# A change to a kernel

A Trainium2 kernel in raw Bass. Each change is traced through the code before it is run; then its result is given, and at the end why.

## The inputs

From the reference program:

~~~python
D_MODEL = 1024
BATCH = 1
SEQ = 1024
DEPTH = 1
PLE_DIM = 256
BLOCK = 128
EPS = 1e-6
ROPE_THETA = 10000.0
RET_HEADS = 4
RET_DK = 128
RET_DV = 128
RET_QKW = RET_HEADS * RET_DK
RET_VW = RET_HEADS * RET_DV
SGU_GROUPS = 4
SGU_GROUP_CH = 128
SGU_WIDTH = SGU_GROUPS * SGU_GROUP_CH
ATT_HEADS = 8
ATT_KV_HEADS = 2
ATT_DH = 64
ATT_GROUP = ATT_HEADS // ATT_KV_HEADS
ATT_QW = ATT_HEADS * ATT_DH
ATT_KVW = ATT_KV_HEADS * ATT_DH
WINDOW = 128
NEG_INF = -1e30
PEER_HEADS = 8
PEER_KEYS = 128
PEER_EXPERTS = PEER_KEYS * PEER_KEYS
PEER_QDIM = 256
PEER_TOPK = 16
IN_WIDTHS = (RET_QKW, RET_QKW, RET_VW, RET_VW,
             SGU_WIDTH, SGU_WIDTH,
             ATT_QW, ATT_KVW, ATT_KVW,
             D_MODEL, D_MODEL, D_MODEL)
D_IN = sum(IN_WIDTHS)
kernel_name = 'hybrid_retention_sgu_swa_peer_encoder'
_drawn_inputs = setup_inputs
def setup_inputs(seed: int = 0) -> dict:
    key = jax.random.key(seed)
    ks = jax.random.split(key, 26)
    nrm = lambda k, shp, sc: jax.random.normal(k, shp, jnp.float32) * sc
    gain = lambda k, shp: 1.0 + 0.05 * jax.random.normal(k, shp, jnp.float32)
    base_decay = jnp.log(2.0 ** (5.0 + jnp.arange(RET_HEADS, dtype=jnp.float32)) - 1.0)
    return {
        'x': nrm(ks[0], (BATCH, SEQ, D_MODEL), 1.0),
        'p': nrm(ks[1], (DEPTH, BATCH, SEQ, PLE_DIM), 1.0),
        'norm_mix': gain(ks[2], (DEPTH, D_MODEL)),
        'w_in': nrm(ks[3], (DEPTH, D_MODEL, D_IN), D_MODEL ** -0.5),
        'ret_decay': base_decay[None, None, :] + nrm(ks[4], (DEPTH, 2, RET_HEADS), 0.1),
        'ret_norm': gain(ks[5], (DEPTH, RET_VW)),
        'sgu_ln_g': gain(ks[6], (DEPTH, SGU_WIDTH)),
        'sgu_ln_b': nrm(ks[7], (DEPTH, SGU_WIDTH), 0.05),
        'sgu_w': nrm(ks[8], (DEPTH, SGU_GROUPS, BLOCK, BLOCK), BLOCK ** -0.5),
        'sgu_b': 1.0 + nrm(ks[9], (DEPTH, SGU_GROUPS, BLOCK), 0.1),
        'att_q_norm': gain(ks[10], (DEPTH, ATT_DH)),
        'att_k_norm': gain(ks[11], (DEPTH, ATT_DH)),
        'att_sink': nrm(ks[12], (DEPTH, ATT_HEADS), 0.5),
        'w_proj_ret': nrm(ks[13], (DEPTH, RET_VW, D_MODEL), RET_VW ** -0.5),
        'w_proj_sgu': nrm(ks[14], (DEPTH, SGU_WIDTH, D_MODEL), SGU_WIDTH ** -0.5),
        'w_proj_att': nrm(ks[15], (DEPTH, ATT_QW, D_MODEL), ATT_QW ** -0.5),
        'w_out': nrm(ks[16], (DEPTH, D_MODEL, D_MODEL), D_MODEL ** -0.5),
        'norm_ffn': gain(ks[17], (DEPTH, D_MODEL)),
        'peer_wq': nrm(ks[18], (DEPTH, D_MODEL, PEER_HEADS * PEER_QDIM), D_MODEL ** -0.5),
        'peer_keys': nrm(ks[19], (DEPTH, PEER_HEADS, 2, PEER_KEYS, PEER_QDIM // 2), (PEER_QDIM // 2) ** -0.5),
        'peer_u': nrm(ks[20], (DEPTH, PEER_EXPERTS, D_MODEL), D_MODEL ** -0.5),
        'peer_v': nrm(ks[21], (DEPTH, PEER_EXPERTS, D_MODEL), PEER_HEADS ** -0.5),
        'norm_ple': gain(ks[22], (DEPTH, D_MODEL)),
        'ple_gate': nrm(ks[23], (DEPTH, D_MODEL, D_MODEL), D_MODEL ** -0.5),
        'ple_proj': nrm(ks[24], (DEPTH, PLE_DIM, D_MODEL), PLE_DIM ** -0.5),
    }
def setup_inputs(seed=0):
    import zlib
    import numpy as np
    out = dict(_drawn_inputs(seed))
    spreads = {}
    factors = {'att_q_norm': 6.827, 'att_k_norm': 6.717, 'att_sink': 8.0, 'norm_ple': 6.931}
    for name, (base, spread) in spreads.items():
        noise = np.random.default_rng([zlib.crc32(name.encode()), seed]).standard_normal(out[name].shape)
        drawn = base * np.exp(spread * noise) if base else spread * noise
        out[name] = __import__('jax').numpy.asarray(drawn.astype(out[name].dtype))
    for name, factor in factors.items():
        out[name] = (out[name] * factor).astype(out[name].dtype)
    return out
~~~

## The kernel

This version passes the check below. Parts that the changes do not touch are left out, as marked.

~~~python
from contextlib import ExitStack
import numpy as np
import concourse.bass as bass
from concourse import mybir
from concourse.alu_op_type import AluOpType as ALU
F32 = mybir.dt.float32
BF16 = mybir.dt.bfloat16
U32 = mybir.dt.uint32
ACT = mybir.ActivationFunctionType
AX = mybir.AxisListType
P = 128
S, D = 1024, 1024
T = S // P
DC = D // P
# ... lines 15 to 19 left out
AH, AKV, AD = 8, 2, 64
AW, AKW = AH * AD, AKV * AD
WIN = 3 * P
NEG = -1e30
PH, PK, PC, TOPK = 8, 128, 128, 16
NSEL = PH * TOPK
CAND = TOPK * TOPK
PLE = 256
HB = 512
KEPT = 3
# ... lines 30 to 36 stand in the diff
    def new(self, nc, name):
        self.taken.append((name, nc.alloc_semaphore(name)))
        return self.taken[-1][1]
    def prime(self, nc):
        for name, semaphore in self.taken:
            if not name.rstrip("0123456789").endswith(("_in", "_step")):
                nc.gpsimd.sem_inc(semaphore, FIRST)
# ... lines 44 to 48 left out
class Order:
    def __init__(self, eng, sem):
        self.eng, self.sem, self.n = eng, sem, 0
    def __call__(self, ins):
        ins.then_inc(self.sem, 1)
        self.n += 1
        self.eng.wait_ge(self.sem, self.n)
    def hold(self):
        self.eng.sem_inc(self.sem, 1)
        self.n += 1
    def turn(self):
        self.hold()
        self.eng.sem_clear(self.sem)
        self.n = 0
def ring(eng, ins, sem, value):
    ins.then_inc(sem, 1)
    eng.wait_ge(sem, value + FIRST)
# ... lines 66 to 69 left out
def matmuls(pe, out, pairs):
    for n, (lhsT, rhs) in enumerate(pairs):
        last = pe.matmul(out, lhsT, rhs, start=(n == 0), stop=(n == len(pairs) - 1))
    return last
# ... lines 74 to 83 left out
class Decays:
    def __init__(self, A, R, sem, sb):
        K = 2 * RH
        self.R, self.K = R, K
        self.Z = {n: sem(n) for n in ("params_in", "lg_ready", "logs_done", "exponents_ready", "exp_done")}
# ... lines 89 to 97 left out
    def loaded(self, eng):
        eng.wait_ge(self.Z["params_in"], 16 * len(self.loads))
# ... lines 100 to 134 left out
def keys_stage(nc, A, R, X):
    NW = 2 * RW + 2 * AKW
    with ExitStack() as ctx:
        sem = lambda n: R["semaphores"].new(nc, "k_" + n)
        sb = lambda n, s: ctx.enter_context(nc.sbuf_tensor("k_" + n, s, F32))
        pb = lambda n, s: ctx.enter_context(nc.psum_tensor("k_" + n, s, F32))
# ... lines 141 to 153 left out
        wk_in, wv_in, wa_in, wp_in, gain_in, x_in, tab_in, pt_in = (sem(n) for n in ("wk_in", "wv_in", "wa_in", "wp_in", "gain_in", "x_in", "tab_in", "pt_in"))
        next_w_in, xnt_out, v_out, kt_out, pp_out = (sem(n) for n in ("next_w_in", "xnt_out", "v_out", "kt_out", "pp_out"))
        Z = {n: sem(n) for n in ("rms_ready square_ready xs_ready xt_done xnt_ready k_done v_done a_done pp_done pp_ready v_ready va_ready k_ready kt_done "
                                 "kt_ready kf_ready kb_ready f_done b_done b_saved f_state ksq_ready kss_ready krms_ready ka_ready kat_done kat_ready "
                                 "eps_ready zeroed dve_step").split()}
        decays = Decays(A, R, sem, sb)
        R["semaphores"].prime(nc)
        block = ctx.enter_context(nc.Block())
        def tiles(eng, tile):
# ... lines 163 to 166 left out
        def _(sp):
            def tile(t, more):
                if more:
                    sp.wait_ge(Z["xs_ready"], t + 1 + FIRST)
                    sp.dma_start(x[:], A["x"][t + 1]).then_inc(x_in, 16)
                sp.wait_ge(Z["xnt_ready"], t + 1 + FIRST)
                sp.dma_start(X["xnt"][t], xnt[:]).then_inc(xnt_out, 16)
                sp.wait_ge(Z["v_ready"], t + 1 + FIRST)
                sp.dma_start(X["v"][t], v[:]).then_inc(v_out, 16)
                sp.wait_ge(Z["pp_ready"], t + 1 + FIRST)
                sp.dma_start(X["pp"][t], pp[:]).then_inc(pp_out, 16)
                if more:
                    sp.dma_start(pt[:], A["p_t"][t + 1]).then_inc(pt_in, 16)
                sp.wait_ge(Z["kt_ready"], t + 1 + FIRST)
                sp.dma_start(X["kt"][t], kt[:]).then_inc(kt_out, 16)
                sp.dma_start(R["w_branches"][:, t, :], A["w_branches_kept"][t]).then_inc(next_w_in, 16)
                if more:
                    sp.wait_ge(Z["ka_ready"], t + 1 + FIRST)
                    sp.dma_start(tab[:], A["rotary"][t + 1]).then_inc(tab_in, 16)
            sp.dma_start(x[:], A["x"][0]).then_inc(x_in, 16)
            decays.load(sp)
            sp.dma_start(w[:, :, 0:RW], A["w_keys"][:, :, 0:RW]).then_inc(wk_in, 16)
            sp.dma_start(w[:, :, RW:2 * RW], A["w_keys"][:, :, RW:2 * RW]).then_inc(wv_in, 16)
            sp.dma_start(tab[:], A["rotary"][0]).then_inc(tab_in, 16)
            sp.dma_start(pt[:], A["p_t"][0]).then_inc(pt_in, 16)
            sp.dma_start(wp[:], A["ple_proj"]).then_inc(wp_in, 16)
            sp.dma_start(w[:, :, 2 * RW:NW], A["w_keys"][:, :, 2 * RW:NW]).then_inc(wa_in, 16)
            sp.dma_start(gain[:], A["att_k_norm"].partition_broadcast(P)).then_inc(gain_in, 16)
# ... lines 195 to 235 left out
        def _(dve):
# ... lines 237 to 288 left out
            dve.wait_ge(gain_in, 16)
            tiles(dve, tile)
        @block.tensor
        def _(pe):
# ... lines 293 to 298 left out
            def tile(t, more):
# ... lines 300 to 309 left out
                for half in range(2):
                    hs = slice(half * HB, (half + 1) * HB)
# ... lines 312 to 328 left out
                for h in range(RH):
                    hs = slice(h * P, (h + 1) * P)
# ... lines 331 to 334 left out
                for h in range(RH):
                    hs = slice(h * P, (h + 1) * P)
# ... lines 337 to 344 left out
def branches_stage(nc, A, R, X):
    Q_A, Q_R, V_S, U_S, G_R = (n * HB for n in range(5))
    with ExitStack() as ctx:
        sem = lambda n: R["semaphores"].new(nc, "b_" + n)
        sb = lambda n, s: ctx.enter_context(nc.sbuf_tensor("b_" + n, s, F32))
        pb = lambda n: ctx.enter_context(nc.psum_tensor("b_" + n, [P, HB], F32))
# ... lines 351 to 368 left out
        par_in, tab_in, kt_in, v_in, mask_in, yt_out = (sem(n) for n in ("par_in", "tab_in", "kt_in", "v_in", "mask_in", "yt_out"))
        xnt_in, w_in, gates_in = sem("xnt_in"), sem("w_in"), sem("gates_in")
# ... lines 371 to 375 left out
        Z = {n: sem(n) for n in names}
# ... lines 377 to 380 left out
        def tiles(eng, tile):
# ... lines 382 to 385 left out
        def _(sp):
            def load(t):
                sp.wait_ge(Z["gr_done"], t + FIRST)
                sp.dma_start(xnt[:], X["xnt"][t].rearrange("p (c n) -> p c n", c=DC)).then_inc(xnt_in, 16)
                sp.wait_ge(Z["qr_ready"], t + FIRST)
                sp.wait_ge(Z["qa_ready"], t + FIRST)
                sp.dma_start(tab[:], A["rotary"][t]).then_inc(tab_in, 16)
                sp.wait_ge(Z["st_done"], t + FIRST)
                sp.dma_start(kt[:], X["kt"][t]).then_inc(kt_in, 16)
                sp.wait_ge(Z["inner_done"], t + FIRST)
                sp.dma_start(v[:], X["v"][t]).then_inc(v_in, 16)
                sp.wait_ge(Z["masked"], t * AH + FIRST)
                sp.dma_start(mask[:], A["window_mask"][t]).then_inc(mask_in, 16)
            def store(t):
# ... lines 400 to 402 left out
                sp.dma_start(X["yt"][t], yt[:]).then_inc(yt_out, 16)
# ... lines 404 to 406 left out
            sp.dma_start(w_last[:], A["w_branches_last"]).then_inc(w_in, 16)
            sp.dma_start(R["ring"][:], A["w_late"][0:2].rearrange("n p c -> p n c")).then_inc(gates_in, 16)
# ... lines 409 to 417 left out
        def _(pe):
            tr = lambda out, x: [pe.transpose(out[:, c * P:(c + 1) * P], x[:, c * P:(c + 1) * P], R["ident"][:]) for c in range(4)][-1]
            def cut(column, out, done):
                late = column // HB >= KEPT
# ... lines 422 to 424 left out
                matmuls(pe, out[:], [(xnt[:, c, :], w(c)) for c in range(DC)]).then_inc(Z[done], 1)
# ... lines 426 to 449 left out
            def scores(t, heads):
                for n in heads:
                    c, half = n // 2, slice(AD * (n % 2), AD * (n % 2) + AD)
                    if n >= 2:
                        pe.wait_ge(Z["masked"], t * AH + n - 1 + FIRST)
                    pe.matmul((p0, p1)[n % 2][:, 0:WIN], qat[half, c * P:(c + 1) * P], win[half, :], start=True, stop=True).then_inc(Z["score_done"], 1)
            def tile(t, before):
# ... lines 457 to 491 left out
                for h in range(RH):
                    hs = slice(h * P, (h + 1) * P)
# ... lines 494 to 507 left out
                for out, done, left, right in ((p5, "inner_done", st, lambda hs: v[:, hs]), (p6, "cross_b_done", qt, lambda hs: R["state_b"][:, t + 1, hs]),
# ... lines 509 to 513 left out
                    for h in range(RH):
                        hs = slice(h * P, (h + 1) * P)
# ... lines 516 to 529 left out
        def _(act):
            def exponentials(t):
                act.wait_ge(Z["max_ready"], t + 1 + FIRST)
                for n in range(AH):
                    ring(act, act.activation(sc[:, n, :], sc[:, n, :], ACT.Exp, bias=att[:, AH + n:AH + n + 1], scale=1.0,
                                             accum_out=att[:, 2 * AH + n:2 * AH + n + 1]), Z["exp_ready"], t * AH + n + 1)
# ... lines 536 to 577 left out
        def _(dve):
# ... lines 579 to 677 left out
            tiles(dve, tile)
            keep_retained(T - 1)
            keep_probs(T - 1, range(AH))
            attended(T - 1)
GROUPS = ((0, 1), (2, 3, 4), (5, 6, 7))
PAIRS = T * NSEL // 2
HEAD_PAIRS = TOPK // 2
RING = 4
# ... lines 686 to 691 stand in the diff
class Job:
    def __init__(self, kind, us, at, n_pa, n_pb, chunk, n_chunks, g=None, i=None, n=None, half=None, j=None, y=None, t=None):
        self.kind, self.us, self.at, self.slot = kind, us, at, None
        self.n_pa, self.n_pb, self.chunk, self.n_chunks = n_pa, n_pb, chunk, n_chunks
        self.pa, self.pb = (), ()
        self.g, self.i, self.n, self.half, self.j, self.y, self.t = g, i, n, half, j, y, t
class Plan:
    def __init__(self):
# ... lines 700 to 709 stand in the diff
        job = Job(kind, us, key, pa, pb, chunk, n_chunks, **at)
        self.jobs.append(job)
        self.of[(kind, *key)] = job
        return job
    def count(self):
        self.jobs.sort(key=lambda job: job.slot)
        self.at = [[] for _ in range(self.n_slots)]
        n_pa = n_pb = 0
        for job in self.jobs:
# ... lines 719 to 723 left out
    def take(self, source, *indices):
        first = len(self.chunks)
        self.chunks += [(source, n) for n in indices]
        return first
    def group(self, g):
        tiles = GROUPS[g]
        k = len(tiles)
        for n in range(UNITS):
            c = self.take("w_late", 3 * n, 3 * n + 1)
            for i in range(k):
                self.add((g, n, i), "gate", 6.9, pa=1, chunk=c, n_chunks=2, g=g, n=n, i=i)
            c = self.take("w_late", 3 * n + 2)
            for i in range(k):
                self.add((g, n, i), "proj", 3.5, pb=1, chunk=c, n_chunks=1, g=g, n=n, i=i)
        for i in range(k):
            self.add((g, i), "turn", 1.8, pb=2, g=g, i=i)
        for half in range(2):
            c = self.take("w_late", 18 + 2 * half, 19 + 2 * half)
            for i in range(k):
                self.add((g, half, i), "out", 6.9, pb=1, chunk=c, n_chunks=2, g=g, half=half, i=i)
        for i in range(k):
            self.add((g, i), "xt", 1.8, pb=2, g=g, i=i)
        y0 = self.n_y
        for y in range(4 * k + 2):
            if y < 4 * k:
                j, i = divmod(y, k)
                if i == 0:
                    c = self.take("w_late", 22 + 2 * j, 23 + 2 * j)
                self.add((g, y), "query", 6.9, pa=1, chunk=c, n_chunks=2, g=g, i=i, j=j, y=y0 + y)
            if 1 <= y <= 4 * k:
                j, i = divmod(y - 1, k)
                self.add((g, y - 1), "qturn", 0.9, pb=1, g=g, i=i, j=j, y=y0 + y - 1)
            if y >= 2:
                j, i = divmod(y - 2, k)
                self.add((g, y - 2), "score", 0.9, pb=1, g=g, i=i, j=j, y=y0 + y - 2)
                self.of["scored", tiles[i], j] = self.jobs[-1]
# ... lines 760 to 766 stand in the diff
                slot, used = slot + 1, 0.0
            if job.kind == "xt":
                slot = max(slot, self.of["out", job.g, 1, job.i].slot + 3)
            job.slot = slot
            used += job.us
            if job is start:
                break
        self.first = slot + 2
        rest = list(jobs)
        us, at = 0.0, float(self.first)
        of_group = [sum(job.us for job in rest if job.g == g) for g in range(len(GROUPS))]
        rate = [PROLOGUE_US] + [0.0] * (len(GROUPS) - 1)
        begin = self.first + of_group[0] / PROLOGUE_US
# ... lines 780 to 799 stand in the diff
        ready = lambda q: self.of["scored", self.order[q][0], self.order[q][1] // 2].slot + 1
        def put(slot, q, part):
            assert slot >= ready(q), (slot, q, ready(q))
            self.parts[slot].append((q, part))
            self.part_slot[q, part] = slot
        for q in range(2):
            for part, after in enumerate((-2, -2, -2, -1)):
                put(self.first + after + q, q, part)
# ... lines 808 to 810 left out
def late_stage(nc, A, R, X):
    plan = Plan()
    with ExitStack() as ctx:
        sem = lambda n: R["semaphores"].new(nc, "l_" + n)
        sb = lambda n, s, d=F32: ctx.enter_context(nc.sbuf_tensor("l_" + n, s, d))
        psum = lambda n, s: ctx.enter_context(nc.psum_tensor("l_" + n, s, F32))
        K = max(len(g) for g in GROUPS)
        rows = sb("rows", [P, SLOTS, 2 * D])
        ring_rest = sb("ring", [P, RING - 2, CHUNK])
# ... lines 820 to 828 stand in the diff
        s_in = sb("s_in", [P, 2, 2, PK])
        hot = sb("hot", [P, TOPK, 2, TOPK])
        top, top_at, top_f = sb("top", [P, 2, TOPK]), sb("top_at", [P, 2, TOPK], U32), sb("top_f", [P, 2, TOPK])
        best, best_at = sb("best", [P, 2, TOPK]), sb("best_at", [P, TOPK], U32)
        part_u, part_f = sb("part_u", [P, 2, TOPK], U32), sb("part_f", [P, 2, TOPK])
        soft, total = sb("soft", [P, 2, TOPK]), sb("total", [P, 2, 3])
        expert, gates = sb("expert", [P, 3, TOPK]), sb("gates", [P, 3, TOPK])
        at = sb("at", [P, 2, TOPK], U32)
        dots, wts = sb("dots", [P, TOPK]), sb("wts", [P, TOPK])
        rms, prms = sb("rms", [P, 3]), sb("prms", [P, 3])
        acc2 = psum("acc2", [P, D])
        pa = [psum(f"pa{n}", [P, HB]) for n in range(2)]
        pb = [psum(f"pb{n}", [P, HB]) for n in range(4)]
# ... lines 842 to 847 left out
        q_of = lambda y: yt[:, (y % 2) * HB:(y % 2 + 1) * HB]
        qt_of = lambda y: yt[:, (2 + y % 2) * HB:(3 + y % 2) * HB]
        so_of = lambda y: yt[:, (4 + y % 2) * HB:(5 + y % 2) * HB]
        chunk = lambda n: R["ring"][:, n % RING, :] if n % RING < 2 else ring_rest[:, n % RING - 2, :]
        wide_chunk = lambda first, c: chunk(first + c // 4).rearrange("p (c n) -> p c n", c=4)[:, c % 4, :]
        nth = lambda g, i: sum(len(group) > i for group in GROUPS[:g + 1])
        n_dve = lambda r: sum(not on_tensor(n) for n in range(r))
        n_pe = lambda r: r - n_dve(r)
        ring_in = [sem(f"ring{n}_in") for n in range(RING)]
# ... lines 857 to 865 stand in the diff
        pa_free, pb_free = [sem(f"pa{n}_free") for n in range(2)], [sem(f"pb{n}_free") for n in range(4)]
        (merged_done, rms_done, rms_ready, xs_ready, prms_done, prms_ready, prstd_ready, out_ready, dve_step, act_step,
         searched, best_ready, parts_ready, converted, neg_ready, exp_ready, sum_ready, gate_ready, chosen, at_ready,
         dot_done, act_done, wts_ready, diag_ready, acc_done, acc2_done, h2_ready, h2t_ready) = (sem(n) for n in (
             "merged_done rms_done rms_ready xs_ready prms_done prms_ready prstd_ready out_ready dve_step act_step "
             "searched best_ready parts_ready converted neg_ready exp_ready sum_ready gate_ready chosen at_ready "
             "dot_done act_done wts_ready diag_ready acc_done acc2_done h2_ready h2t_ready").split())
        block = ctx.enter_context(nc.Block())
        def wait(eng, semaphore, n):
            if n > 0:
                eng.wait_ge(semaphore, n)
# ... lines 877 to 880 left out
        def loaded(eng, n):
            wait(eng, ring_in[n % RING], (n // RING + (n % RING >= 2)) * 16)
# ... lines 883 to 886 left out
        def _(sp):
            def load_chunk(n):
                if n >= RING:
                    before = plan.last_job[n - RING]
                    if before.pa:
                        sp.wait_ge(pa_done, before.pa[-1] + 1)
                    else:
                        sp.wait_ge(pb_done, before.pb[-1] + 1)
                source, at = plan.chunks[n]
                sp.dma_start(chunk(n), A[source][at]).then_inc(ring_in[n % RING], 16)
            def load_group(g):
                if g:
                    k = len(GROUPS[g - 1])
                    sp.wait_ge(pa_done, plan.of["query", g - 1, 4 * k - 1].pa[0] + 1)
                for i, t in enumerate(GROUPS[g]):
                    sp.dma_start(xt[:, i, :], X["xnt"][t]).then_inc(xg_in[i], 16)
# ... lines 903 to 909 left out
            def load_branch(g, n):
                if n > 1:
                    sp.wait_ge(pb_done, plan.of["proj", g, n - 2, len(GROUPS[g]) - 1].pb[0] + 1)
                for i, t in enumerate(GROUPS[g]):
                    sp.dma_start(y_of(n, i), X["yt"][t][:, n % 3 * RW:(n % 3 + 1) * RW]).then_inc(yt_in[n % 2][i], 16)
            def load_x(g):
                for i, t in enumerate(GROUPS[g]):
                    sp.wait_ge(pb_done, plan.of["turn", g, i].pb[-1] + 1)
                    sp.dma_start(merged[:, i, :], A["x"][t]).then_inc(x_in[i], 16)
            def load_keys(g):
                sp.wait_ge(merged_done, sum(len(group) for group in GROUPS[:g + 1]))
                sp.dma_start(keys, A["peer_keys_t"]).then_inc(keys_in, 16)
            def store_normed(g, i):
                sp.wait_ge(xs_ready, sum(len(group) for group in GROUPS[:g]) + i + 1)
                sp.dma_start(X["xn"][GROUPS[g][i]], xt[:, i, :]).then_inc(xn_out[i], 16)
            def load_scores(q):
# ... lines 926 to 928 left out
                wait(sp, searched, q - 1)
                sp.dma_start(s_in[:, q % 2, :, :], X["s"][t][:, h * 2 * PK:(h + 1) * 2 * PK].rearrange("p (a b) -> p a b", a=2)).then_inc(scores_in[q % 2], 16)
            def load_xn(t):
                g = [n for n, group in enumerate(GROUPS) if t in group][0]
                i = GROUPS[g].index(t)
                sp.wait_ge(xn_out[i], nth(g, i) * 16)
                wait(sp, dot_done, (t - 1) * NSEL)
                sp.dma_start(xn[:, t % 2, :], X["xn"][t]).then_inc(xn_in[t % 2], 16)
            def load_h(t):
# ... lines 938 to 951 stand in the diff
                load_chunk(n)
            chunks_at, scores_at, normed_at = ([[] for _ in range(plan.n_slots)] for _ in range(3))
            for g, group in enumerate(GROUPS):
                for i in range(len(group)):
                    normed_at[plan.of["out", g, 1, i].slot + 3].append((g, i))
            for n in range(RING, len(plan.chunks)):
                chunks_at[plan.last_job[n - RING].slot].append(n)
            for q, (t, h) in enumerate(plan.order):
                scores_at[max(plan.part_slot[q - 2, 2] if q > 1 else 0, plan.of["scored", t, h // 2].slot)].append(q)
            for s in range(plan.n_slots):
                for g in range(len(GROUPS)):
                    for n in range(2, UNITS):
                        if s == plan.of["proj", g, n - 2, len(GROUPS[g]) - 1].slot:
                            load_branch(g, n)
                    if s == plan.of["turn", g, len(GROUPS[g]) - 1].slot:
                        load_x(g)
                        load_keys(g)
                    if g and s == plan.of["score", g - 1, 4 * len(GROUPS[g - 1]) - 1].slot:
                        load_group(g)
                for g, i in normed_at[s]:
# ... lines 972 to 993 stand in the diff
        def _(pool):
            def row(r):
                c, n = divmod(r, TOPK)
                if n == 0:
                    pool.wait_ge(chosen, c + 1)
                    pool.tensor_copy(at[:, c % 2, :], expert[:, c % 3, :]).then_inc(at_ready, 1)
                    pool.wait_ge(at_ready, c + 1)
                if r >= SLOTS:
                    if on_tensor(r - SLOTS):
                        pool.wait_ge(acc2_done, n_pe(r - SLOTS) + 1)
                    else:
                        pool.wait_ge(acc_done, n_dve(r - SLOTS) + 1)
                pool.indirect_dma_start(out=rows[:, r % SLOTS, :], out_offset=None, in_=A["peer_uv"],
                                        in_offset=bass.IndirectOffsetOnAxis(ap=at[:, c % 2, n:n + 1], axis=0)).then_inc(row_in[r % SLOTS], 16)
            for r in range(T * NSEL):
                row(r)
            for k in range(SLOTS):
                pool.wait_ge(row_in[k], len(range(k, T * NSEL, SLOTS)) * 16)
        @block.tensor
        def _(pe):
            def into_pa(n):
                wait(pe, pa_free[n % 2], n // 2)
                return pa[n % 2]
            def into_pb(n):
                wait(pe, pb_free[n % 4], n // 4)
                return pb[n % 4]
            def turn8(job, x_c):
                for half in range(2):
                    out = into_pb(job.pb[half])
                    for c in range(4):
                        last = pe.transpose(out[:, c * P:(c + 1) * P], x_c(half * 4 + c), R["ident"][:])
                    last.then_inc(pb_done, 1)
            def gate(job):
# ... lines 1027 to 1031 left out
                matmuls(pe, into_pa(job.pa[0])[:], [(xt[:, job.i, c * P:(c + 1) * P], wide_chunk(job.chunk, c)) for c in range(DC)]).then_inc(pa_done, 1)
            def proj(job):
# ... lines 1034 to 1036 left out
                matmuls(pe, into_pb(job.pb[0])[:], [(y_of(job.n, job.i)[:, c * P:(c + 1) * P], wide_chunk(job.chunk, c)) for c in range(4)]).then_inc(pb_done, 1)
            def turn(job):
                pe.wait_ge(merged_done, sum(len(group) for group in GROUPS[:job.g]) + job.i + 1)
                turn8(job, lambda c: merged[:, job.i, c * P:(c + 1) * P])
            def out(job):
# ... lines 1042 to 1046 left out
                matmuls(pe, into_pb(job.pb[0])[:], [(mt(job.i)[:, c * P:(c + 1) * P], wide_chunk(job.chunk, c)) for c in range(DC)]).then_inc(pb_done, 1)
            def turn_normed(job):
                pe.wait_ge(xs_ready, sum(len(group) for group in GROUPS[:job.g]) + job.i + 1)
                turn8(job, lambda c: xt[:, job.i, c * P:(c + 1) * P])
            def query(job):
# ... lines 1052 to 1056 left out
                matmuls(pe, into_pa(job.pa[0])[:], [(xt[:, job.i, c * P:(c + 1) * P], wide_chunk(job.chunk, c)) for c in range(DC)]).then_inc(pa_done, 1)
# ... lines 1058 to 1062 left out
                last.then_inc(pb_done, 1)
            def score(job):
                pe.wait_ge(keys_in, 16 * (job.g + 1))
                freed_pb(pe, qturn_of[job.y].pb[0])
                o = into_pb(job.pb[0])
                for c in range(4):
                    last = pe.matmul(o[:, c * P:(c + 1) * P], qt_of(job.y)[:, c * P:(c + 1) * P], keys[:, job.j * 4 + c, :], start=True, stop=True)
# ... lines 1070 to 1083 stand in the diff
                if first:
                    wait(pe, h2_ready, r // NSEL)
                for half in range(2):
                    hs = slice(half * HB, (half + 1) * HB)
                    ins = pe.matmul(acc2[:, hs], diag[n_pe(r) % DIAGS][:], rows[:, r % SLOTS, D + half * HB:D + (half + 1) * HB], start=first, stop=last)
                ins.then_inc(acc2_done, 1)
            query_of = {job.y: job for job in plan.jobs if job.kind == "query"}
            qturn_of = {job.y: job for job in plan.jobs if job.kind == "qturn"}
            programs = {"gate": gate, "proj": proj, "turn": turn, "out": out, "xt": turn_normed, "query": query, "qturn": turn_query, "score": score,
# ... lines 1093 to 1102 left out
        def _(act):
            order = Order(act, act_step)
            def sigmoid_gate(job):
                act.wait_ge(pa_done, job.pa[0] + 1)
                if job.n:
                    freed_pb(act, plan.of["proj", job.g, job.n - 1, job.i].pb[0])
                act.activation(sg(job.i), pa[job.pa[0] % 2][:], ACT.Sigmoid).then_inc(pa_free[job.pa[0] % 2], 1)
            def keep_merged(job):
                for half in range(2):
                    n = job.pb[half]
                    act.wait_ge(pb_done, n + 1)
                    act.copy(mt(job.i)[:, half * HB:(half + 1) * HB], pb[n % 4][:]).then_inc(pb_free[n % 4], 1)
            def norm(g, i):
                k = sum(len(group) for group in GROUPS[:g]) + i
                freed_pb(act, plan.of["out", g, 1, i].pb[0])
                wait(act, rms_ready, k)
                act.activation(xt[:, i, :], merged[:, i, :], ACT.Square, accum_out=rms[:, 0:1]).then_inc(rms_done, 1)
                act.dma_start(X["h"][GROUPS[g][i]], merged[:, i, :]).then_inc(h_out[i], 16)
                act.wait_ge(rms_done, k + 1)
                wait(act, xs_ready, k)
                act.activation(rms[:, 1:2], rms[:, 0:1], ACT.Sqrt, scale=1.0 / D, bias=R["eps"][:]).then_inc(rms_ready, 1)
            def keep_normed(job):
                g, i = job.g, job.i
                act.wait_ge(xn_out[i], nth(g, i) * 16)
                for half in range(2):
# ... lines 1128 to 1131 left out
                    act.copy(xt[:, i, half * HB:(half + 1) * HB], pb[n % 4][:]).then_inc(pb_free[n % 4], 1)
            def keep_query(job):
                n = job.pa[0]
                act.wait_ge(pa_done, n + 1)
                if job.y > 1:
                    act.wait_ge(pb_done, qturn_of[job.y - 2].pb[0] + 1)
                act.copy(q_of(job.y), pa[n % 2][:]).then_inc(pa_free[n % 2], 1)
# ... lines 1139 to 1142 left out
            def keep_scores(job):
                n, y = job.pb[0], job.y
                act.wait_ge(pb_done, n + 1)
                wait(act, s_out[y % 2], y // 2 * 16)
                act.copy(so_of(y), pb[n % 4][:]).then_inc(pb_free[n % 4], 1)
                freed_pb(act, n)
                act.dma_start(X["s"][GROUPS[job.g][job.i]][:, job.j * HB:(job.j + 1) * HB], so_of(y)).then_inc(s_out[y % 2], 16)
            def norm_sum(job):
                t = job.t
# ... lines 1152 to 1158 stand in the diff
            def keep_sum(job):
                norm_sum(job)
                act.wait_ge(prms_ready, job.t + 1)
                for half in range(2):
                    n = job.pb[half]
                    act.wait_ge(pb_done, n + 1)
                    for c in range(4):
                        col = half * 4 + c
                        ins = act.mul(ht[:, col * P:(col + 1) * P], pb[n % 4][:, c * P:(c + 1) * P], R["col_ple"][:, col:col + 1])
                    ins.then_inc(pb_free[n % 4], 1)
            def sigmoid_sum(job):
                n = job.pa[0]
                act.wait_ge(prstd_ready, job.t + 1)
                act.wait_ge(pa_done, n + 1)
                wait(act, out_ready, job.t)
                act.activation(o[:, job.half * HB:(job.half + 1) * HB], pa[n % 2][:], ACT.Sigmoid, scale=prms[:, 2:3]).then_inc(pa_free[n % 2], 1)
# ... lines 1175 to 1179 left out
            def exponentials(q):
# ... lines 1181 to 1183 left out
                act.activation(soft[:, q % 2, :], best[:, q % 2, :], ACT.Exp, bias=total[:, q % 2, 0:1], scale=1.0, accum_out=total[:, q % 2, 1:2]).then_inc(exp_ready, 1)
# ... lines 1185 to 1189 left out
            def weights(g):
# ... lines 1191 to 1195 left out
                for r in (2 * g, 2 * g + 1) if on_tensor(2 * g) else (2 * g + 1, 2 * g):
                    m = r % TOPK
                    ins = act.mul(wts[:, m:m + 1], dots[:, m:m + 1], gates[:, c % 3, m:m + 1])
                    if on_tensor(r):
                        order(ins)
                        wait(act, acc2_done, n_pe(r) - DIAGS + 1)
                        act.mul(diag[n_pe(r) % DIAGS][:], R["ident"][:], wts[:, m:m + 1]).then_inc(diag_ready, 1)
# ... lines 1203 to 1227 left out
            for i in range(K):
                act.wait_ge(h_out[i], nth(len(GROUPS) - 1, i) * 16)
        @block.vector
        def _(dve):
# ... lines 1232 to 1238 left out
            def merge(job):
                half, br = divmod(job.n, 3)
# ... lines 1241 to 1244 left out
                if br == 0:
                    wait(dve, h_out[job.i], (nth(job.g, job.i) - 1) * 16)
                    evacuate(n, tt(m, pb[n % 4][:], sg(job.i), ALU.mult))
                else:
                    evacuate(n, tt(part_sum, pb[n % 4][:], sg(job.i), ALU.mult))
                    ins = tt(m, m, part_sum, ALU.add)
                    if job.n == UNITS - 1:
                        ins.then_inc(merged_done, 1)
                        dve.wait_ge(merged_done, sum(len(group) for group in GROUPS[:job.g]) + job.i + 1)
# ... lines 1254 to 1261 left out
            def scale(g, i):
# ... lines 1263 to 1265 left out
                dve.wait_ge(gain_in, 16)
                dve.scalar_tensor_tensor(out=xt[:, i, :], in0=merged[:, i, :], scalar=rms[:, 2:3], in1=gain[:], op0=ALU.mult, op1=ALU.mult).then_inc(xs_ready, 1)
                dve.wait_ge(xs_ready, k + 1)
            def reciprocal_rms(job):
                dve.wait_ge(prms_ready, job.t + 1)
                if job.t:
                    freed_pa(dve, plan.of["pgate", job.t - 1, 1].pa[0])
                dve.reciprocal(prms[:, 2:3], prms[:, 1:2]).then_inc(prstd_ready, 1)
                dve.wait_ge(prstd_ready, job.t + 1)
            def output(t):
                for half in range(2):
# ... lines 1277 to 1283 stand in the diff
                    eight = slice(8 * k, 8 * k + 8)
                    order(dve.max(values[:, eight], scores))
                    order(dve.max_index(where[:, eight], values[:, eight], scores))
                    if k == 0:
                        order(dve.match_replace(out=scores, in_to_replace=values[:, eight], in_values=scores, imm_value=-3e38))
            def search_keys(q, half):
                dve.wait_ge(scores_in[q % 2], (q // 2 + 1) * 16)
                wait(dve, converted, q)
                top16(s_in[:, q % 2, half, :], top[:, half, :], top_at[:, half, :])
            def search_pairs(q):
                tt(grid(cand[:]), top[:, 0, :].unsqueeze(2).to_broadcast(square), top[:, 1, :].unsqueeze(1).to_broadcast(square), ALU.add).then_inc(searched, 1)
                dve.wait_ge(searched, q + 1)
                wait(dve, gate_ready, q - 1)
# ... lines 1297 to 1301 left out
            def choose(q):
                dve.wait_ge(converted, q + 1)
                wait(dve, at_ready, q - 2)
# ... lines 1305 to 1313 left out
            def dot(r):
                t, n = r // NSEL, r % TOPK
                if r % NSEL == 0:
                    dve.wait_ge(xn_in[t % 2], (t // 2 + 1) * 16)
                dve.wait_ge(row_in[r % SLOTS], (r // SLOTS + 1) * 16)
                u = rows[:, r % SLOTS, 0:D]
                dve.scalar_tensor_tensor(out=u, in0=u, scalar=1.0, in1=xn[:, t % 2, :], op0=ALU.mult, op1=ALU.mult,
                                         accum_out=dots[:, n:n + 1]).then_inc(dot_done, 1)
            def weigh(r):
                t, n = r // NSEL, r % TOPK
# ... lines 1324 to 1336 stand in the diff
            for g, group in enumerate(GROUPS):
                for i in range(len(group)):
                    scales_at[plan.of["out", g, 1, i].slot + 3].append((g, i))
            for s in range(plan.n_slots):
                order.turn()
                for g, i in scales_at[s]:
                    scale(g, i)
                for job in plan.at[s - 1] if s else ():
# ... lines 1345 to 1364 left out
SPILLS = {"xnt": [T, P, DC * P], "v": [T, P, RW], "kt": [T, P, RW], "yt": [T, P, 3 * RW], "pp": [T, P, D], "h": [T, P, D], "xn": [T, P, D],
          "s": [T, P, 2 * PH * PK]}
def build_program(nc, A, X=None):
    if X is None:
        X = {n: nc.dram_tensor(f"kept_{n}", s, F32).ap() for n, s in SPILLS.items()}
    with ExitStack() as ctx:
# ... lines 1371 to 1373 left out
        R["ring"] = ctx.enter_context(nc.sbuf_tensor("all_ring", [P, 2, CHUNK], F32))
# ... lines 1375 to 1383 left out
def constants():
# ... lines 1385 to 1401 left out
    return {"rotary": table, "window_mask": mask, "distance": distance, "exponent_col": exponents, "ident": np.eye(P, dtype=np.float32),
            "iota16": np.tile(np.arange(TOPK, dtype=np.float32), (P, 1))}
def layout(x, p, norm_mix, w_in, ret_decay, ret_norm, sgu_ln_g, sgu_ln_b, sgu_w, sgu_b, att_q_norm, att_k_norm, att_sink, w_proj_ret, w_proj_sgu,
           w_proj_att, w_out, norm_ffn, peer_wq, peer_keys, peer_u, peer_v, norm_ple, ple_gate, ple_proj):
    c = np.ascontiguousarray
    chunks = lambda w: c(np.asarray(w).reshape(-1, P, w.shape[-1]).transpose(1, 0, 2))
# ... lines 1408 to 1413 left out
    q_a = np.concatenate([q_a[:, s] for s in by_head], axis=1)
    wpa = np.concatenate([np.asarray(w_proj_att[0])[s] for s in by_head], axis=0)
    def quarters(w):
        w = np.asarray(w).reshape(-1, 4, P, HB).transpose(0, 2, 1, 3)
        return [part.reshape(P, CHUNK) for part in w]
    late = []
    for n in range(UNITS):
        half, br = divmod(n, 3)
# ... lines 1422 to 1428 stand in the diff
        "x": c(np.asarray(x[0]).reshape(T, P, D)),
# ... lines 1430 to 1436 stand in the diff
        "norm_mix_col": col(norm_mix[0]), "ret_norm_col": col(ret_norm[0]), "norm_ple_col": col(norm_ple[0]), "norm_ffn": np.asarray(norm_ffn[0]),
        "ret_decay": np.asarray(ret_decay[0]).reshape(2 * RH), "att_sink": np.asarray(att_sink[0])[heads],
        "att_q_norm": np.asarray(att_q_norm[0]), "att_k_norm": np.asarray(att_k_norm[0]),
        "sgu_ln_g": np.asarray(sgu_ln_g[0]), "sgu_ln_b": np.asarray(sgu_ln_b[0]),
        "sgu_w_t": c(np.asarray(sgu_w[0]).transpose(2, 0, 1)), "sgu_b_col": c(np.asarray(sgu_b[0]).T),
    }
    return {n: c(a) for n, a in (arrays | constants()).items()}
def kernel(**inputs):
# ... lines 1445 to 1448 left out
    A = {n: nc.dram_tensor(f"in_{n}", a.shape, mybir.dt.from_np(a.dtype), kind="ExternalInput").ap() for n, a in arrays.items()}
    A["out"] = nc.dram_tensor("out", (T, P, D), F32, kind="ExternalOutput").ap()
# ... lines 1451 to 1453 left out
~~~

## The check

Each version is built for the chip and then run in the instruction-level simulator with its race detector on. The run must end, and the outputs must be finite and agree with the reference within bounds. A version can fail by a data race, a semaphore race, a deadlock, NaN or inf, wrong values, a read of memory that it has not written, or a refusal by the build. The simulator fills memory that was never written with NaN and refuses most reads of bytes that still belong to an earlier tile.

## Change 1, to the kernel above

~~~diff
--- before.py
+++ after.py
@@ -30,7 +30,7 @@
 NR = 4 * (RD // 2)
 NA = 2 * (AD // 2)
 FIRST = 1
-SLOTS = 6
+SLOTS = 11
 class Semaphores:
     def __init__(self):
         self.taken = []
@@ -686,6 +686,8 @@
 CHUNK = 2048
 UNITS = 6
 DIAGS = 3
+ACCS = 3
+PLE_TILES = ((0, 1), (2, 3, 4, 5, 6, 7))
 PROLOGUE_US = 6.5
 def on_tensor(r):
     return r % 2 == 1 or r % 8 == 6
@@ -700,10 +702,12 @@
         self.jobs, self.chunks, self.last_job = [], [], {}
         self.n_y = 0
         self.of = {}
-        for g in range(len(GROUPS)):
-            self.group(g)
+        self.group(0)
+        self.group(1)
+        self.ple(PLE_TILES[0])
+        self.group(2)
+        self.ple(PLE_TILES[1])
         self.place()
-        self.ple()
         self.count()
         self.searches()
     def add(self, key, kind, us, pa=0, pb=0, chunk=None, n_chunks=0, **at):
@@ -760,7 +764,7 @@
         self.n_y += 4 * k
     def place(self):
         slot, used = 0, 0.0
-        jobs = iter(self.jobs)
+        jobs = iter([job for job in self.jobs if job.t is None])
         start = self.of["score", 0, 1]
         for job in jobs:
             if used >= PROLOGUE_US or job.kind == "xt":
@@ -780,20 +784,32 @@
         for g in range(1, len(GROUPS)):
             end = self.first + GROUPS[g][0] * NSEL // 2 - 2 * HEAD_PAIRS - 8
             rate[g] = of_group[g] / (end - begin)
-            begin = end
+            begin = self.first + len(PLE_TILES[0]) * NSEL // 2 + 6
         for job in rest:
+            if job.g == 2:
+                at = max(at, float(begin))
             if job.kind == "xt":
                 at = max(at, self.of["out", job.g, 1, job.i].slot + 3.0)
             job.slot = int(at)
             at += job.us / rate[job.g]
         self.end = self.first + PAIRS
         self.n_slots = self.end + 10
-    def ple(self):
+        self.place_ple()
+    def ple(self, tiles):
+        c = self.take("w_late", 30, 31, 32, 33)
+        for t in tiles:
+            self.add((t,), "hturn", 1.8, pb=2, t=t)
+            for half in range(2):
+                self.add((t, half), "pgate", 6.9, pa=1, chunk=c + 2 * half, n_chunks=2, t=t, half=half)
+    def place_ple(self):
+        free = 0
         for t in range(T):
-            slot = self.first + (t + 1) * NSEL // 2
-            for after, job in ((1, self.add((t,), "hturn", 1.8, pb=2, t=t)), (3, self.add((t, 0), "pgate", 6.9, pa=1, t=t, half=0)),
-                               (4, self.add((t, 1), "pgate", 6.9, pa=1, t=t, half=1))):
-                job.slot = slot + after
+            queries = [job.slot for job in self.jobs if job.kind == "query" and job.g <= (t not in PLE_TILES[0]) + 1]
+            slot = max(self.first + (t + 1) * NSEL // 2, max(queries) + 4, free)
+            self.of["hturn", t].slot = slot + 1
+            for half in range(2):
+                self.of["pgate", t, half].slot = slot + 3 + half
+            free = slot + 6
     def searches(self):
         self.order = [(t, h) for t in range(T) for h in range(PH)]
         self.parts, self.part_slot = [[] for _ in range(self.n_slots)], {}
@@ -820,9 +836,8 @@
         xt = sb("xt", [P, K, D])
         yt = sb("yt", [P, 2 * K * RW])
         merged = sb("merged", [P, K, D])
-        wg = sb("wg", [P, DC, D])
         ht, o = sb("ht", [P, D]), sb("o", [P, D])
-        xn, acc = sb("xn", [P, 2, D]), sb("acc", [P, 2, D])
+        xn, acc = sb("xn", [P, 2, D]), sb("acc", [P, ACCS, D])
         sgk = sb("sgk", [P, 2 * PH * PK])
         gain = sb("gain", [P, D])
         diag = [sb(f"diag{n}", [P, P]) for n in range(DIAGS)]
@@ -857,9 +872,9 @@
         xg_in, x_in = ([sem(f"{n}{i}_in") for i in range(K)] for n in ("xg", "x"))
         yt_in = [[sem(f"yt{n}_{i}_in") for i in range(K)] for n in range(2)]
         h_out, xn_out = [sem(f"h{i}_out") for i in range(K)], [sem(f"xn{i}_out") for i in range(K)]
-        keys_in, gain_in, wg_in = sem("keys_in"), sem("gain_in"), sem("wg_in")
+        keys_in, gain_in = sem("keys_in"), sem("gain_in")
         s_out, scores_in = [sem(f"s{n}_out") for n in range(2)], [sem(f"scores{n}_in") for n in range(2)]
-        xn_in, acc_in = [sem(f"xn{n}_in") for n in range(2)], [sem(f"acc{n}_in") for n in range(2)]
+        xn_in, acc_in = [sem(f"xn{n}_in") for n in range(2)], [sem(f"acc{n}_in") for n in range(ACCS)]
         row_in = [sem(f"row{n}_in") for n in range(SLOTS)]
         pp_in, out_done = sem("pp_in"), sem("out_done")
         pa_done, pb_done = sem("pa_done"), sem("pb_done")
@@ -938,14 +953,14 @@
                 g = [n for n, group in enumerate(GROUPS) if t in group][0]
                 i = GROUPS[g].index(t)
                 sp.wait_ge(h_out[i], nth(g, i) * 16)
-                wait(sp, out_done, (t - 1) * 16)
-                sp.dma_start(acc[:, t % 2, :], X["h"][t]).then_inc(acc_in[t % 2], 16)
+                wait(sp, out_done, (t - ACCS + 1) * 16)
+                sp.dma_start(acc[:, t % ACCS, :], X["h"][t]).then_inc(acc_in[t % ACCS], 16)
             def load_pp(t):
                 sp.wait_ge(pa_done, plan.of["pgate", t, 1].pa[0] + 1)
                 sp.dma_start(ht[:], X["pp"][t]).then_inc(pp_in, 16)
             def store_tile(t):
                 sp.wait_ge(out_ready, t + 1)
-                sp.dma_start(A["out"][t], acc[:, t % 2, :]).then_inc(out_done, 16)
+                sp.dma_start(A["out"][t], acc[:, t % ACCS, :]).then_inc(out_done, 16)
             load_group(0)
             sp.dma_start(gain[:], A["norm_ffn"].partition_broadcast(P)).then_inc(gain_in, 16)
             for n in range(2, RING):
@@ -972,22 +987,20 @@
                     store_normed(g, i)
                 for q in scores_at[s]:
                     load_scores(q)
-                if s == 8:
-                    sp.dma_start(wg[:], A["ple_gate"]).then_inc(wg_in, 16)
                 for t in range(T):
                     g = [n for n, group in enumerate(GROUPS) if t in group][0]
                     stored = plan.of["out", g, 1, GROUPS[g].index(t)].slot + 5
                     if s == max(stored, plan.first - 1 if t < 2 else plan.first + (t - 1) * NSEL // 2 + 1):
                         load_xn(t)
-                    if s == max(stored, plan.first - 1 if t < 2 else plan.first + (t - 1) * NSEL // 2 + 9):
+                    given = plan.of["pgate", t - ACCS, 1].slot + 4 if t >= ACCS else 0
+                    if s == max(stored, plan.first - 1 if t < 2 else plan.first + (t - 1) * NSEL // 2 + 9, given):
                         load_h(t)
                 for n in chunks_at[s]:
                     load_chunk(n)
                 for t in range(T):
-                    after = s - plan.first - (t + 1) * NSEL // 2
-                    if after == 4:
+                    if s == plan.of["pgate", t, 1].slot:
                         load_pp(t)
-                    if after == 7:
+                    if s == plan.of["pgate", t, 1].slot + 3:
                         store_tile(t)
             sp.wait_ge(out_done, T * 16)
         @block.gpsimd
@@ -1070,14 +1083,13 @@
                 last.then_inc(pb_done, 1)
             def turn_sum(job):
                 pe.wait_ge(h2_ready, job.t + 1)
-                turn8(job, lambda c: acc[:, job.t % 2, c * P:(c + 1) * P])
+                turn8(job, lambda c: acc[:, job.t % ACCS, c * P:(c + 1) * P])
             def gate_product(job):
-                if job.t == 0:
-                    pe.wait_ge(wg_in, 16)
+                loaded(pe, job.chunk)
+                loaded(pe, job.chunk + 1)
                 for n in plan.of["hturn", job.t].pb:
                     freed_pb(pe, n)
-                hs = slice(job.half * HB, (job.half + 1) * HB)
-                matmuls(pe, into_pa(job.pa[0])[:], [(ht[:, c * P:(c + 1) * P], wg[:, c, hs]) for c in range(DC)]).then_inc(pa_done, 1)
+                matmuls(pe, into_pa(job.pa[0])[:], [(ht[:, c * P:(c + 1) * P], wide_chunk(job.chunk, c)) for c in range(DC)]).then_inc(pa_done, 1)
             def weigh(r):
                 first, last = n_pe(r) == n_pe(r // NSEL * NSEL), n_pe(r) + 1 == n_pe((r // NSEL + 1) * NSEL)
                 pe.wait_ge(diag_ready, n_pe(r) + 1)
@@ -1152,7 +1164,7 @@
                 act.wait_ge(h2_ready, t + 1)
                 wait(act, out_ready, t)
                 wait(act, prms_ready, t)
-                act.activation(ht[:], acc[:, t % 2, :], ACT.Square, accum_out=prms[:, 0:1]).then_inc(prms_done, 1)
+                act.activation(ht[:], acc[:, t % ACCS, :], ACT.Square, accum_out=prms[:, 0:1]).then_inc(prms_done, 1)
                 act.wait_ge(prms_done, t + 1)
                 wait(act, prstd_ready, t)
                 act.activation(prms[:, 1:2], prms[:, 0:1], ACT.Sqrt, scale=1.0 / D, bias=R["eps"][:]).then_inc(prms_ready, 1)
@@ -1277,7 +1289,7 @@
                     freed_pa(dve, plan.of["pgate", t, half].pa[0])
                 dve.wait_ge(pp_in, (t + 1) * 16)
                 order(tt(o[:], o[:], ht[:], ALU.mult))
-                tt(acc[:, t % 2, :], acc[:, t % 2, :], o[:], ALU.add).then_inc(out_ready, 1)
+                tt(acc[:, t % ACCS, :], acc[:, t % ACCS, :], o[:], ALU.add).then_inc(out_ready, 1)
                 dve.wait_ge(out_ready, t + 1)
             def top16(scores, values, where):
                 for k in range(2):
@@ -1324,13 +1336,13 @@
                 dve.wait_ge(wts_ready, n_dve(r) + 1)
                 wait(dve, acc_done, n_dve(r))
                 if r % NSEL == 0:
-                    dve.wait_ge(acc_in[t % 2], (t // 2 + 1) * 16)
-                dve.scalar_tensor_tensor(out=acc[:, t % 2, :], in0=rows[:, r % SLOTS, D:2 * D], scalar=wts[:, n:n + 1], in1=acc[:, t % 2, :],
+                    dve.wait_ge(acc_in[t % ACCS], (t // ACCS + 1) * 16)
+                dve.scalar_tensor_tensor(out=acc[:, t % ACCS, :], in0=rows[:, r % SLOTS, D:2 * D], scalar=wts[:, n:n + 1], in1=acc[:, t % ACCS, :],
                                          op0=ALU.mult, op1=ALU.add).then_inc(acc_done, 1)
             def finish(t):
                 dve.wait_ge(acc_done, n_dve((t + 1) * NSEL))
                 dve.wait_ge(acc2_done, n_pe((t + 1) * NSEL))
-                tt(acc[:, t % 2, :], acc[:, t % 2, :], acc2[:], ALU.add).then_inc(h2_ready, 1)
+                tt(acc[:, t % ACCS, :], acc[:, t % ACCS, :], acc2[:], ALU.add).then_inc(h2_ready, 1)
                 dve.wait_ge(h2_ready, t + 1)
             programs = {"proj": merge, "out": add_input, "hturn": reciprocal_rms}
             scales_at = [[] for _ in range(plan.n_slots)]
@@ -1422,7 +1434,7 @@
         cols = slice(half * HB, (half + 1) * HB)
         late += quarters((g0, g1, g2)[br][:, cols])
         late += quarters((np.asarray(w_proj_ret[0]), np.asarray(w_proj_sgu[0]), wpa)[br][:, cols])
-    for w_square in (np.asarray(w_out[0]), np.asarray(peer_wq[0])):
+    for w_square in (np.asarray(w_out[0]), np.asarray(peer_wq[0]), np.asarray(ple_gate[0])):
         for column in range(0, w_square.shape[1], HB):
             late += quarters(w_square[:, column:column + HB])
     arrays = {
@@ -1430,7 +1442,7 @@
         "p_t": c(np.asarray(p[0, 0]).reshape(T, P, 2, P).transpose(0, 3, 2, 1)),
         "w_keys": chunks(np.concatenate([k_r, v_r, k_a, v_a], axis=1)),
         "w_branches_kept": c(np.concatenate([q_a, q_r, v_s], axis=1).reshape(DC, P, KEPT * HB)), "w_branches_last": chunks(np.concatenate([u_s, g_r], axis=1)),
-        "w_late": np.stack(late), "ple_gate": chunks(ple_gate[0]),
+        "w_late": np.stack(late),
         "ple_proj": chunks(ple_proj[0]),
         "peer_keys_t": c(np.asarray(peer_keys[0]).reshape(2 * PH, PK, PC).transpose(2, 0, 1)),
         "peer_uv": np.concatenate([peer_u[0], peer_v[0]], axis=1),
~~~

### Trace

1. The diff, in order.
 - `SLOTS` 6→11: `rows`, `row_in`, pool reuse waits.
 - `ACCS = 3`, `PLE_TILES`.
 - `Plan.__init__`: `ple` is interleaved with the groups, before `place`.
 - `place`: filters `job.t is None`; group 2 gets a new begin; `place_ple` chooses slots.
 - `ple`: takes `w_late` chunks 30..33.
 - `wg`, `wg_in` and its load are removed; `acc` gets three buffers, `acc_in` three semaphores.
 - `load_h`, `store_tile`: modulus `ACCS`, the `out_done` wait becomes `(t - ACCS + 1) * 16`.
 - SP triggers for `load_h`, `load_pp` and `store_tile` follow the `pgate` slots.
 - `gate_product` reads ring chunks; `% ACCS` in PE, ACT and DVE.
 - Host: `ple_gate` joins `w_late`.

2. Space. Before the omitted allocations, in bytes per partition: `rows` 11·8192 = 90112; ring parts 16384 + 16384; `xt` 12288; `yt` 12288; `merged` 12288; `ht`, `o` 8192; `xn` 8192; `acc` 12288; `sgk` 8192; `gain` 4096; `diag` 1536; `s_in` 2048; `hot` 2048. That is 206336. The small tiles (`top` through `prms`) add about 1650, giving about 207990. Usable is about 212992 (208 KiB by the Trainium skill's SBUF page). About 5000 bytes remain for `ident`, `eps` and other persistent tensors whose lines are left out. `ident` takes 512. The total cannot be closed, but nothing printed exceeds the limit.

3. Does `w_late` hold the right parts at 30..33? Units give 6·3 = 18, `w_out` 2·2 = 4 (22), `peer_wq` 4·2 = 8 (30), `ple_gate` 2·2 = 4 (34). Half 0 takes 30, 31 and half 1 takes 32, 33. `quarters` lays out `[P, 4, HB]`, and `wide_chunk(first, c)` picks `chunk(first + c // 4)`, block `c % 4`, as the queries do. The matmul operands stay SBUF fp32 and the output one 2 KiB PSUM bank. Values and legality close.

4. Chunk numbers: group 0 takes 0..29, group 1 30..59, first `ple` 60..63, group 2 64..93, second `ple` 94..97. Each `ple` occupies all four ring slots. Can that block a group? Write F for `plan.first`. Group 1 ends near F+104. Tile 0 has `slot = max(F+64, queries+4, 0)`, about F+104, so its `pgate` jobs are near F+107 and F+108. Tile 1 has slot F+128, `pgate` at F+131 and F+132. Group 2 starts at `begin` = F+128+6 = F+134. Chunks 64, 65 wait on `pgate(1,0)` and 66, 67 on `pgate(1,1)`, both before F+134. Closed.

5. Chunks 94..97 follow group 2's last queries, near F+290. Tile 2's slot is about F+294, tile 3's about F+300, tile 4's F+320, tile 5's F+384, tile 6's F+448, tile 7's F+512. The last store is at F+512+7, below `n_slots` = F+522. `loaded(pe, 60)` waits 15·16 on `ring0_in`, matching loads 4, 8, …, 60; `loaded(pe, 94)` waits 24·16 on ring 2, matching 2, 6, …, 94. Closed.

6. Eleven row slots: can `at[:, c % 2, :]` be overwritten while an indirect DMA reads it? At row r = 16c, the old content served rows r-32..r-17. Before issuing row r-1, the pool waited for consumption of row r-12, and consumption of all rows up to it follows from the counts for both consumers, save possibly the latest few of the other kind; row r-17 lies at least five back, and rows alternate at that distance or less. No overwrite is seen. The final drain uses `range(k, T * NSEL, SLOTS)`, so the counts follow.

7. `ht` and `o`: tile 3's `hturn` is at its slot + 1, about F+301. `norm_sum` still has `wait(act, out_ready, t)`, so `ht` is rewritten only after tile 2's output has read it. Where DVE calls `output` and `finish` is left out; nothing is concluded from it.

8. `acc` fill side: tile t uses `acc_in[t % 3]` and DVE waits `(t // 3 + 1) * 16`. Tiles 0, 3, 6 count 16, 32, 48 on buffer 0. One load per semaphore is outstanding. Closed.

9. `acc` reuse side: is `wait(sp, out_done, (t - ACCS + 1) * 16)` met only by the stores it names? All stores share `out_done`: `sp.dma_start(A["out"][t], acc[:, t % ACCS, :]).then_inc(out_done, 16)`.
 - Tile 3: the wait is 16 and means store 0. `load_h(3)` is at max(stored, F+2·64+9 = F+137, `given` about F+112) = F+137.
 - Store 1 is issued at `pgate(1,1).slot + 3` = F+132+3 = F+135, earlier on the same SP queue.
 - So at the wait two stores have been issued, able to add 32, and the wait asks for 16.

10. Does something order store 0's completion before store 1's issue? `store_tile(1)` waits only `out_ready` ≥ 2, a DVE increment. The earlier `load_h(1)` and `load_h(2)` waits have values -16 and 0, and `wait` skips those. The other printed `out_done` wait is the final `T * 16`. Printed SP lines therefore put no wait on `out_done` between stores 0 and 1. Both read different `acc` buffers, so buffer reuse does not order them either.

11. The Trainium skill's DMA page says each of up to 16 engines posts its own +1, completion is not FIFO per issuing engine, and two DMAs in flight sharing one semaphore can pass a wait before the earlier has landed. It asks for one semaphore per in-flight slot. If nothing orders the two, eight increments from store 0 and eight from store 1 meet 16 while store 0 still reads `acc[:, 0, :]`.

12. In the earlier code `load_h(t)` came at offset 9 of the tile and waited for `(t - 1) * 16`, with store t-2 at offset 7 as the last one issued: the wait covered every issued store, so its meaning was unique. The third buffer lowers the value by 16 without moving that trigger.

13. Other trips. `load_h(4)` waits 32 at F+201 with stores 0 and 1 issued: clean. `load_h(5)` waits 48 near F+302, after store 2 and before store 3: clean. `load_h(6)` waits 64 at F+329, while store 4 went at F+327: the same case again. `load_h(7)` waits 80 at F+393, with store 5 at F+391: the same case.

14. Weighing: chunk schedule, values and three-buffer fill counts hold; space is tight but not shown to overflow. The possible `out_done` ambiguity first appears at tile 3. In simulated time store 0 is probably long finished, so values would likely be right; the overwrite of `acc` would be the consequence of an ambiguous wait. The forecast is a semaphore race on `out_done`.

Verdict before the run: it fails with a semaphore race (chance of passing: 22 in 100).

### Result

The version passed the check. It also gave the right result on a Trainium2 chip.

## Why change 1 passed

A near version deadlocked:

~~~text
DeadlockException: Deadlock detected!
simulate(): machine quiescent with 5 timeline(s) still parked — deadlock:
  Core 0: SP waits for an instruction of its own.
  The program has branches, so an instruction said to be still to come may never run.
  Core 0: SP is stuck at I-2444 (DMACopy, kernel.py:957): l_out_done (Sem145) is 32 and must be >= 48. SP I-2475 (DMACopy, kernel.py:963) would add 16, but comes 18 instructions after this wait, on the same engine; 5 more instructions would add to it.
[cut]
~~~

From that version to this one:

~~~diff
--- before.py
+++ after.py
@@ -993,5 +993,6 @@
                     if s == max(stored, plan.first - 1 if t < 2 else plan.first + (t - 1) * NSEL // 2 + 1):
                         load_xn(t)
-                    if s == max(stored, plan.first - 1 if t < 2 else plan.first + (t - 1) * NSEL // 2 + 9):
+                    given = plan.of["pgate", t - ACCS, 1].slot + 4 if t >= ACCS else 0
+                    if s == max(stored, plan.first - 1 if t < 2 else plan.first + (t - 1) * NSEL // 2 + 9, given):
                         load_h(t)
                 for n in chunks_at[s]:
~~~

The easiest place to break is SP's program order around `load_h(5)`. Write F for `plan.first`.

`load_h(t)` runs `wait(sp, out_done, (t - ACCS + 1) * 16)`, so tile 5 needs 48, the stores of tiles 0, 1 and 2. The old trigger places it at F+4·64+9 = F+265. But `place_ple` holds tile 2 until group 2's queries are done, `max(queries) + 4`, near F+294, and `store_tile(2)` runs three slots after `pgate(2,1)`. SP would wait for its own later store.

`given = plan.of["pgate", t - ACCS, 1].slot + 4 if t >= ACCS else 0` moves the load to one slot after that store, still before tile 5's rows begin at F+320.

The near version lacks `given`, and its message fits: `l_out_done` is 32 and must be 48, the missing store comes 18 instructions later on SP, and five more (tiles 3 to 7) follow. The rule comes from the code and the message: an in-order engine cannot pass a wait whose increment it issues later.

The printed chunk numbers, the fill counts and the `row_in` counts also agree with their waits.

The trace in hindsight. The forecast of step 14 went wrong, and it rested on step 11. Step 9 holds: tile 3's wait for 16 does come after stores 0 and 1 are issued, and no printed SP line waits on `out_done` between them. Step 11 let eight increments of each meet the wait, and step 14 took it as settled that the checker would report it. The run reported no race. The message counts a store as one `would add 16`; likely the checker also takes these two stores in order, which no run shows.

The Trainium skill's DMA page does not promise that order for stores of one queue in general. The passing version still waits for 16 after both stores are issued; its correct chip run does not prove that order.

Step 13 listed `load_h(5)` near F+302 as clean without naming `given` as the term that moves it from F+265; that was the decisive place. Step 12 says that the trigger is not moved, which holds for tile 3 but not for tile 5. Step 6 reached the right end loosely: row r-6 itself waits for row r-17's consumption before row r is issued.

To carry over. When a change delays a store in a statically slotted in-order queue, recompute the slot of each wait on that store for every tile and check that the store is issued first. Keep a possible mixing of DMA increments apart from a certain deadlock when forecasting.
